# A change to a kernel

A Trainium2 kernel in Tile. Each change is traced through the code before it is run; then its result is given, and at the end why.

## The inputs

From the reference program:

~~~python
D_MODEL = 1024
BATCH = 1
SEQ = 2048
DEPTH = 2
N_A_LAYERS = DEPTH // 2
N_B_LAYERS = DEPTH - N_A_LAYERS
SSM_EXPAND = 2
D_INNER = SSM_EXPAND * D_MODEL
SSM_HEAD_DIM = 64
SSM_HEADS = D_INNER // SSM_HEAD_DIM
SSM_GROUPS = 4
SSM_HPG = SSM_HEADS // SSM_GROUPS
D_STATE = 128
CONV_WIDTH = 4
CONV_CH = D_INNER + 2 * SSM_GROUPS * D_STATE
SSM_IN = D_INNER + CONV_CH + SSM_HEADS
CHUNK = 128
ATT_HEADS = 16
KV_HEADS = 4
HEAD_DIM = 64
Q_PER_KV = ATT_HEADS // KV_HEADS
ATT_WIDTH = ATT_HEADS * HEAD_DIM
KV_WIDTH = KV_HEADS * HEAD_DIM
WINDOW = 128
BLOCK = WINDOW
ROPE_THETA = 10000.0
PLE_DIM = 256
EPS = 1e-6
kernel_name = 'yoco_ssd_swa_sink_hybrid'
_drawn_inputs = setup_inputs
def setup_inputs(seed: int = 0) -> dict:
    key = jax.random.key(seed)
    ks = jax.random.split(key, 24)
    f32 = jnp.float32
    def nrm(k, shape, scale):
        return jax.random.normal(k, shape, f32) * scale
    dt0 = jnp.exp(jax.random.uniform(ks[7], (N_A_LAYERS, SSM_HEADS), f32, np.log(1e-3), np.log(1e-1)))
    offs = jax.random.randint(ks[3], (BATCH, 1), 0, 1024, jnp.int32)
    return {
        'x': nrm(ks[0], (BATCH, SEQ, D_MODEL), 1.0),
        'p': nrm(ks[1], (DEPTH, BATCH, SEQ, PLE_DIM), 1.0),
        'positions': (offs + jnp.arange(SEQ, dtype=jnp.int32)[None, :]).astype(jnp.int32),
        'ssm_norm_w': 1.0 + nrm(ks[2], (N_A_LAYERS, D_MODEL), 0.05),
        'ssm_in_w': nrm(ks[4], (N_A_LAYERS, D_MODEL, SSM_IN), D_MODEL ** -0.5),
        'ssm_conv_w': nrm(ks[5], (N_A_LAYERS, CONV_WIDTH, CONV_CH), CONV_WIDTH ** -0.5),
        'ssm_conv_b': nrm(ks[6], (N_A_LAYERS, CONV_CH), 0.02),
        'ssm_dt_bias': dt0 + jnp.log(-jnp.expm1(-dt0)),
        'ssm_a_log': jnp.log(jax.random.uniform(ks[8], (N_A_LAYERS, SSM_HEADS), f32, 1.0, 16.0)),
        'ssm_d': 1.0 + nrm(ks[9], (N_A_LAYERS, SSM_HEADS), 0.1),
        'ssm_gnorm_w': 1.0 + nrm(ks[10], (N_A_LAYERS, D_INNER), 0.05),
        'ssm_out_w': nrm(ks[11], (N_A_LAYERS, D_INNER, D_MODEL), D_INNER ** -0.5),
        'kv_norm_w': 1.0 + nrm(ks[12], (D_MODEL,), 0.05),
        'kv_w': nrm(ks[13], (D_MODEL, 2 * KV_WIDTH), D_MODEL ** -0.5),
        'k_norm_w': 1.0 + nrm(ks[14], (HEAD_DIM,), 0.05),
        'attn_norm_w': 1.0 + nrm(ks[15], (N_B_LAYERS, D_MODEL), 0.05),
        'attn_in_w': nrm(ks[16], (N_B_LAYERS, D_MODEL, 2 * ATT_WIDTH), D_MODEL ** -0.5),
        'q_norm_w': 1.0 + nrm(ks[17], (N_B_LAYERS, HEAD_DIM), 0.05),
        'attn_sinks': nrm(ks[18], (N_B_LAYERS, ATT_HEADS), 0.5),
        'attn_out_w': nrm(ks[19], (N_B_LAYERS, ATT_WIDTH, D_MODEL), ATT_WIDTH ** -0.5),
        'ple_norm_w': 1.0 + nrm(ks[20], (DEPTH, D_MODEL), 0.05),
        'ple_gate_w': nrm(ks[21], (DEPTH, D_MODEL, D_MODEL), D_MODEL ** -0.5),
        'ple_proj_w': nrm(ks[22], (DEPTH, PLE_DIM, D_MODEL), 0.5 * PLE_DIM ** -0.5),
    }
def setup_inputs(seed=0):
    import zlib
    import numpy as np
    out = dict(_drawn_inputs(seed))
    spreads = {}
    factors = {'ssm_conv_b': 2.765,
     'kv_norm_w': 8.0,
     'k_norm_w': 8.0,
     'attn_norm_w': 8.0,
     'q_norm_w': 8.0,
     'attn_sinks': 200.0,
     'ple_norm_w': 8.0}
    for name, (base, spread) in spreads.items():
        noise = np.random.default_rng([zlib.crc32(name.encode()), seed]).standard_normal(out[name].shape)
        drawn = base * np.exp(spread * noise) if base else spread * noise
        out[name] = __import__('jax').numpy.asarray(drawn.astype(out[name].dtype))
    for name, factor in factors.items():
        out[name] = (out[name] * factor).astype(out[name].dtype)
    return out
~~~

## The kernel

This version passes the check below. Parts that the changes do not touch are left out, as marked.

~~~python
import math
from contextlib import ExitStack
import concourse.bass as bass
import concourse.tile as tile
from concourse import mybir
from concourse.masks import make_identity
from concourse._compat import with_exitstack
F32 = mybir.dt.float32
F32R = mybir.dt.float32r
I32 = mybir.dt.int32
AF = mybir.ActivationFunctionType
ALU = mybir.AluOpType
AX = mybir.AxisListType
PSUM = bass.MemoryType.PSUM
DRAM = bass.MemoryType.DRAM
EPS = 1e-6
NEG = -1.0e30
RSQRT_SEED = 1597463007.0
# ... lines 19 to 31 stand in the diff
    nc = tc.nc
    NB = xT.shape[0]
    T = 512
    NS = NB * 4
# ... lines 36 to 60 stand in the diff
        ti = t.bitcast(I32)
        nc.vector.tensor_scalar(ti, x.bitcast(I32), 1, None, op0=ALU.logical_shift_right)
        nc.vector.tensor_scalar(y.bitcast(I32), ti, -1.0, RSQRT_SEED, op0=ALU.mult, op1=ALU.add)
        for _ in range(3):
            nc.vector.scalar_tensor_tensor(t, y, -0.5, y, op0=ALU.mult, op1=ALU.mult)
# ... lines 66 to 73 stand in the diff
        nc.vector.tensor_scalar(x, rb[:, 0:4], 1.0 / n, EPS, op0=ALU.mult, op1=ALU.add)
        y = rsqrt_newton(pool, x, 4, "rms")
# ... lines 76 to 82 stand in the diff
    class Stream:
        def __init__(self, pool, stage, seq, ahead):
            self.pool, self.stage, self.seq, self.ahead = pool, stage, seq, ahead
            self.ready, self.at = [], 0
        def _load(self):
            i, scale, nk = self.seq[self.at]
            self.at += 1
            raw = self.stage.tile([128, 1024], F32, tag="ws", name=f"ws{self.at}")
            nc.sync.dma_start(raw, wts[i])
            w = self.pool.tile([128, 2, 1024], F32R, tag="w", name=f"w{self.at}")
            if scale is None:
                split(w[:, 0, :], w[:, 1, :], raw)
            else:
                m = 1024 // nk
                for k in range(nk):
                    sl = slice(k * m, k * m + m)
                    sc = scale[:, k : k + 1]
                    nc.scalar.activation(w[:, 0, sl], raw[:, sl], AF.Copy, scale=sc)
                    nc.vector.scalar_tensor_tensor(w[:, 1, sl], raw[:, sl], sc, w[:, 0, sl].bitcast(F32),
                                                   op0=ALU.mult, op1=ALU.subtract)
            self.ready.append(w)
        def get(self, i):
# ... lines 105 to 173 stand in the diff
            t = lambda n: one.tile([128, 128], F32, tag=n, name=n)
            e, s, s2, q = t("spe"), t("sps"), t("sp2"), t("spq")
            dt = one.tile([128, 128], F32, tag="dt", name=f"dt{b}", bufs=2)
# ... lines 177 to 182 left out
            nc.vector.tensor_tensor(s2, s, s, op=ALU.mult)
            nc.vector.tensor_scalar(q, s2, 1.0 / 15, None, op0=ALU.mult)
            for d in (13, 11, 9, 7, 5, 3):
# ... lines 186 to 192 stand in the diff
            nc.tensor.matmul(pm[:, 0:128], tri, dA, start=True, stop=True)
            nc.tensor.matmul(pm[:, 128:256], ones, dA, start=True, stop=True)
            nc.tensor.matmul(pm[:, 256:384], dA, tri, start=True, stop=True)
            ac = one.tile([128, 128], F32, tag="ac", name=f"ac{b}", bufs=2)
# ... lines 197 to 206 left out
            R = one.tile([32, 1024], F32R, tag="R", name=f"R{b}")
            for i in range(2):
                nc.gpsimd.dma_start(R[16 * i : 16 * i + 16].rearrange("q (r i) -> q r i", r=8), at[:, i])
            DT[b] = (dt, ac, wend, cdec, R)
# ... lines 211 to 224 stand in the diff
                ps = gemm()
                raw = tp.tile([128, T + 3], F32, tag="raw", name="raw")
                nc.gpsimd.tensor_copy(raw[:, 0:3], carry[:, ch])
                nc.scalar.copy(raw[:, 3 : T + 3], ps)
                nc.gpsimd.tensor_copy(carry[:, ch], raw[:, T : T + 3])
                acc = tp.tile([128, T], F32, tag="acc", name="acc")
                tap = lambda j: cw[:, 4 * ch + j : 4 * ch + j + 1]
                nc.scalar.activation(acc, ps, AF.Identity, scale=tap(3), bias=cw[:, 96 + ch : 97 + ch])
                for j in (2, 1, 0):
# ... lines 234 to 245 stand in the diff
            for t in (4, 5, 0, 1, 2, 3):
                steps.append(lambda t=t: conv(t))
            for t in range(4):
                steps.append(lambda t=t: zz(t))
            if g == 2 and b + 1 < NB:
                steps.insert(4, lambda: norm_in(b + 1))
            return steps
        def ssd_steps(n):
            b, g = divmod(n, 4)
            xbc, sz = X.pop(n)
            dt, ac, wend, cdec, R = DT[b]
            st8 = {}
            def prep(c):
                cs = slice(c * 128, c * 128 + 128)
# ... lines 260 to 269 stand in the diff
                nc.vector.tensor_tensor(xw, xt, wend[:, col].unsqueeze(2).broadcast_to((128, 8, 64)), op=ALU.mult)
                bt = sp.tile([128, 128], F32, tag="bt", name="bt")
                nc.scalar.copy(bt, bc[:, 0:128])
                cbm = sp.tile([128, 128], F32, tag="cbm", name="cbm")
# ... lines 274 to 276 left out
            def half(c, hf):
                cs = slice(c * 128, c * 128 + 128)
                xdt, xw, bt, cbm, y = st8[c]
                ab = pa.tile([128, 4, 128], F32, tag="abc", name="abc", bufs=2)
# ... lines 281 to 283 left out
                ea = sp.tile([128, 4, 128], F32, tag="ea", name="ea")
                nc.scalar.activation(ea, ab, AF.Exp)
                seg = sp.tile([128, 4, 128], F32, tag="seg", name="seg")
                for h in range(4):
# ... lines 288 to 294 stand in the diff
                        h = 4 * hf + 2 * t + r
                        o = y[64 * r : 64 * r + 64, 2 * hf + t, :]
# ... lines 297 to 301 left out
            def fin(c):
                cs = slice(c * 128, c * 128 + 128)
                col = slice(c * 32 + 8 * g, c * 32 + 8 * g + 8)
                xdt, xw, bt, cbm, y = st8.pop(c)
                st = pa.tile([128, 512], F32, tag="st", name="st")
                nc.tensor.matmul(st, bt, xw.rearrange("p a b -> p (a b)"), start=True, stop=True)
                pv = prev[:, g].rearrange("p (a b) -> p a b", a=8)
                nc.vector.tensor_tensor(pv, pv, cdec[:, col].unsqueeze(2).broadcast_to((128, 8, 64)), op=ALU.mult)
# ... lines 310 to 339 stand in the diff
                if ib >= len(B) or (ia < len(A) and ia * len(B) <= ib * len(A)):
                    A[ia]()
                    ia += 1
                else:
                    B[ib]()
# ... lines 345 to 355 stand in the diff
        pg = sb.enter_context(tc.tile_pool(name="pgb", bufs=3, space=PSUM))
        pa = sb.enter_context(tc.tile_pool(name="pab", bufs=1, space=PSUM))
        def t2k(name, dt=F32):
            return t2.tile([128, T], dt, tag="t2k", name=name)
        mask = bc.tile([128, 256], F32, name="mask")
        nc.gpsimd.memset(mask, 0.0)
        nc.gpsimd.affine_select(out=mask, in_=mask, pattern=[[1, 256]], compare_op=ALU.is_ge, fill=NEG, base=-1,
                                channel_multiplier=-1)
# ... lines 364 to 370 stand in the diff
        nc.vector.tensor_copy(posf, posi)
        csd = dram.tile([2, 128, NS, 32], F32, name="csd")
        cosr = t2k("cosr")[:, 0 : NS * 32].rearrange("p (s f) -> p s f", f=32)
        sinr = t2k("sinr")[:, 0 : NS * 32].rearrange("p (s f) -> p s f", f=32)
# ... lines 375 to 400 left out
        nc.sync.dma_start(csd[0], cosr)
        nc.sync.dma_start(csd[1], sinr)
# ... lines 403 to 467 stand in the diff
                t = 2 * i + j
                ps = pg.tile([128, T], F32, tag="g", name="o1")
                mm3(ps, w, K8[:4], Y1[b], slice(128 * j, 128 * j + 128))
                nc.vector.tensor_tensor(H[b][:, t], ps, H[b][:, t], op=ALU.add)
        class Sq:
            def __init__(self):
                self.acc = None
            def add(self, src):
                if self.acc is None:
                    self.acc = t2.tile([128, T], F32, tag="sqa", name="sqa", bufs=1)
                    nc.scalar.activation(self.acc, src, AF.Square)
                    return
# ... lines 480 to 504 stand in the diff
        def rope_pair(ps, r, cos, sin, s0):
            qn = t2k("qn")
            q4 = qn.rearrange("p (g d) -> p g d", d=64)
            nc.vector.tensor_tensor(q4, ps.rearrange("p s (h d) -> p (s h) d", d=64),
# ... lines 509 to 511 left out
            bcast = lambda x, n: x[:, s0 : s0 + 2].unsqueeze(2).broadcast_to((128, 2, 4, n))
# ... lines 513 to 518 left out
        def tok_unit(a):
            w2 = [ws.get(0) for _ in range(2)]
            res = []
            for sp_ in range(2):
                ps = pg.tile([128, 2, 256], F32, tag="g", name="tk")
                for s in range(2):
                    tok = slice((2 * sp_ + s) * 128, (2 * sp_ + s) * 128 + 128)
                    for k in range(8):
                        w = w2[k // 4].rearrange("p i (k m) -> p i k m", k=4)[:, :, k % 4]
                        for j, (x, y) in enumerate(((0, 0), (0, 1), (1, 0))):
                            nc.tensor.matmul(ps[:, s], a[k][:, x, tok], w[:, y], start=k == 0 and j == 0,
# ... lines 530 to 544 stand in the diff
            raw = bc.tile([128, 2, 4, 32], F32, tag="tabr", name=pre + "r")
            for i in range(2):
                nc.sync.dma_start(raw[:, i], csd[i, :, 4 * b : 4 * b + 4])
            cr, sr = raw[:, 0], raw[:, 1]
# ... lines 549 to 554 left out
        def attention(b, a, qts, oraw):
            par = a % 2
            ph = slice(64 * par, 64 * par + 64)
            for s in range(4):
                qT = qts[s]
                keys = slice(s * 128, s * 128 + 256)
                P = t4.tile([128, 4, 256], F32, tag="t4k", name="P")
                mx = sm.tile([128, 4], F32, tag="mx", name="mx")
                for hh in range(2):
                    sc = pa.tile([128, 2, 256], F32, tag="sc", name="sc", bufs=2)
# ... lines 565 to 571 left out
                sink = vc("sink", 4 * a, 4)
# ... lines 573 to 586 left out
                pv = pa.tile([128, T], F32, tag="pv", name="pv")
                for kh in range(2):
# ... lines 589 to 592 left out
                    nc.scalar.copy(ptS, pt.rearrange("p h q -> p (h q)"))
                    nc.tensor.matmul(pv[ph, :], VV[:, s + kh, 64 * a : 64 * a + 64], ptS, start=kh == 0, stop=kh == 1)
                nc.scalar.copy(oraw[ph, :, s * 128 : s * 128 + 128],
                               pv[ph, :].rearrange("p (h q) -> p h q", h=4))
# ... lines 597 to 633 stand in the diff
                nc.vector.memset(VV[:, 0], 0.0)
            else:
                nc.scalar.copy(KT[:, :, 0:128], KT[:, :, 512:640].bitcast(F32))
# ... lines 637 to 643 stand in the diff
                for j in range(2):
                    nc.scalar.copy(kd[:, :, j], kr)
                kl = t2k("kl", F32R)
# ... lines 647 to 654 left out
                pt = pa.tile([128, 2, 2, 128], F32R, tag="tr", name="klp", bufs=2)
                for s in range(2):
                    for pr in range(2):
                        nc.tensor.transpose(pt[:, pr, s], kl[:, s * 256 + pr * 128 : s * 256 + pr * 128 + 128], identr)
# ... lines 659 to 671 stand in the diff
                    qr = rope_pair(pss[i], r[:, 8 * i : 8 * i + 8], cq, sq, 2 * i)
                    qs = t4.tile([128, 8, 2, 64], F32R, tag="t4k", name="qs")
                    nc.scalar.copy(qs[:, :, hi], qr)
                    nc.vector.tensor_tensor(qs[:, :, lo], qr, qs[:, :, hi].bitcast(F32), op=ALU.subtract)
                    for s in range(2):
# ... lines 677 to 707 stand in the diff
    x = f("x")[0]
    S = x.shape[0]
    NB = S // 512
# ... lines 711 to 714 left out
    xT = chan(x)
    pT = np.stack([chan(p[0]), chan(p[1])])
    pos = np.ascontiguousarray(np.asarray(i["positions"])[0].reshape(S // 128, 128).T)
    def tiles(w, m):
        k, n = w.shape
        a = w.reshape(k // 128, 128, n // m, m).transpose(2, 1, 0, 3)
        nk = k // 128
# ... lines 722 to 725 left out
    cols = []
# ... lines 727 to 740 left out
    vec = np.zeros((128, NV), np.float32)
# ... lines 742 to 764 left out
def kernel(**inputs):
# ... lines 766 to 771 left out
    for n, a in arrays.items():
        feeds[f"in_{n}"] = a
        args.append(nc.dram_tensor(f"in_{n}", a.shape, mybir.dt.from_np(a.dtype), kind="ExternalInput").ap())
    nb = arrays["xT"].shape[0]
    args.append(nc.dram_tensor("out_h", (nb, 128, 8, 512), F32, kind="ExternalOutput").ap())
# ... lines 777 to 780 left out
~~~

## The check

Each version is built for the chip and then run in the instruction-level simulator with its race detector on. The run must end, and the outputs must be finite and agree with the reference within bounds. A version can fail by a data race, a semaphore race, a deadlock, NaN or inf, wrong values, a read of memory that it has not written, or a refusal by the build. The simulator fills memory that was never written with NaN and refuses most reads of bytes that still belong to an earlier tile. Tile gives a tile its slot at its first write; tiles of one tag take their slots in the order in which the code first writes them, while other ready work may be reordered; a deadlock over slots is found when the kernel is built.

## Change 1, to the kernel above

~~~diff
--- before.py
+++ after.py
@@ -19,13 +19,14 @@
 _V = {}
 _off = 0
 for _n, _w in (
-    ("convw", 96), ("convb", 24), ("ssmn", 8), ("plen", 16), ("kvn", 8), ("atn", 8), ("dsk", 16),
-    ("gnw", 16), ("dtb", 1), ("alog", 32), ("sink", 16), ("qnw", 64), ("knw", 64), ("invf", 32),
+    ("convw", 96), ("convb", 24), ("ssmn", 8), ("dsk", 16), ("gnw", 16), ("dtb", 1), ("alog", 32),
+    ("plen", 16), ("kvn", 8), ("atn", 8), ("sink", 16), ("qnw", 64), ("knw", 64), ("invf", 32),
 ):
     _V[_n] = (_off, _off + _w)
     _off += _w
 NV = _off
-WB = 2
+NVA = _V["plen"][0]
+NACT = 20
 W_IN, W_O1, W_O2, W_G0, W_P0, W_KV, W_Q, W_GT, W_AO, W_G1, W_P1, W_END = 0, 40, 48, 56, 64, 66, 70, 78, 86, 94, 102, 104
 @with_exitstack
 def trunk(ctx: ExitStack, tc: tile.TileContext, xT, pT, pos, wts, wdt, vec, out):
@@ -36,25 +37,18 @@
     cst = ctx.enter_context(tc.tile_pool(name="cst", bufs=1))
     dram = ctx.enter_context(tc.tile_pool(name="dram", bufs=1, space=DRAM))
     ydr = [dram.tile([128, 16, T], F32, tag=f"y{b}", name=f"ydr{b}") for b in range(NB)]
-    V = cst.tile([128, NV], F32, name="V")
-    nc.sync.dma_start(V, vec)
+    V = cst.tile([128, NV - NVA], F32, name="V")
+    nc.sync.dma_start(V, vec[:, NVA:])
+    VA = []
     def vc(name, i=0, n=1):
         o = _V[name][0] + i
-        return V[:, o : o + n]
+        return VA[0][:, o : o + n] if o < NVA else V[:, o - NVA : o - NVA + n]
     ident = cst.tile([128, 128], F32, name="ident")
     make_identity(nc, ident)
     identr = cst.tile([128, 128], F32R, name="identr")
     nc.vector.tensor_copy(identr, ident)
     ones = cst.tile([128, 128], F32, name="ones")
     nc.vector.memset(ones, 1.0)
-    tri = cst.tile([128, 128], F32, name="tri")
-    nc.gpsimd.memset(tri, 1.0)
-    nc.gpsimd.affine_select(out=tri, in_=tri, pattern=[[1, 128]], compare_op=ALU.is_ge, fill=0.0,
-                            base=0, channel_multiplier=-1)
-    cw = cst.tile([128, 120], F32, name="cw")
-    nc.vector.tensor_scalar(cw, V[:, _V["convw"][0] : _V["convb"][1]], 0.5, None, op0=ALU.mult)
-    gnw = cst.tile([128, 16], F32, name="gnw")
-    nc.vector.tensor_scalar(gnw, vc("gnw", 0, 16), 0.5, None, op0=ALU.mult)
     def rsqrt_newton(pool, x, n, tag):
         y = pool.tile([128, n], F32, tag=tag + "y", name=tag + "y")
         t = pool.tile([128, n], F32, tag=tag + "t", name=tag + "t")
@@ -66,8 +60,8 @@
             nc.vector.tensor_tensor(t, t, x, op=ALU.mult)
             nc.vector.scalar_tensor_tensor(y, t, 1.5, y, op0=ALU.add, op1=ALU.mult)
         return y
-    def rms_bcast(pool, psum, tag, acc, n):
-        rb = psum.tile([128, T], F32, tag=tag, name="rb")
+    def rms_bcast(pool, psum, tag, acc, n, want_y=False, **kw):
+        rb = psum.tile([128, T], F32, tag=tag, name="rb", **kw)
         for s in range(4):
             nc.tensor.matmul(rb[:, s : s + 1], acc[:, s * 128 : s * 128 + 128], ones[:, 0:1], start=True, stop=True)
         x = pool.tile([128, 4], F32, tag="rmsx", name="rmsx")
@@ -76,7 +70,7 @@
         for s in range(4):
             nc.tensor.matmul(rb[:, s * 128 : s * 128 + 128], y[:, s : s + 1].broadcast_to((128, 128)), ident,
                              start=True, stop=True)
-        return rb
+        return (rb, y) if want_y else rb
     def split(hi, lo, src):
         nc.scalar.activation(hi, src, AF.Copy)
         nc.vector.tensor_tensor(lo, src, hi.bitcast(F32), op=ALU.subtract)
@@ -105,69 +99,120 @@
             while self.at < len(self.seq) and len(self.ready) < 1 + self.ahead:
                 self._load()
             return self.ready.pop(0)
-    def mm3(ps, w, a, ks, first, last, mcol=128):
+    def wview(w, nk):
+        return w.rearrange("p i (k m) -> p i k m", k=nk)
+    def mm3(ps, w, ks, act, cols=slice(0, 128), first=True, last=True):
         n = len(ks)
         for j, (kw, ka) in enumerate(ks):
             for r, (p, q) in enumerate(((0, 0), (0, 1), (1, 0))):
-                nc.tensor.matmul(ps, w[p][:, kw, :], a[q][:, ka, :], start=first and j == 0 and r == 0,
+                nc.tensor.matmul(ps, w[:, p, kw, cols], act[ka][:, q], start=first and j == 0 and r == 0,
                                  stop=last and j == n - 1 and r == 2)
+    K8 = [(k, k) for k in range(8)]
+    wp = ctx.enter_context(tc.tile_pool(name="wp", bufs=3))
+    wst = ctx.enter_context(tc.tile_pool(name="wst", bufs=2))
+    hp = ctx.enter_context(tc.tile_pool(name="hp", bufs=2))
+    ap = ctx.enter_context(tc.tile_pool(name="ap", bufs=NACT))
+    def act_tiles(n, name, dt=F32R):
+        return [ap.tile([128, 2, T], dt, tag="act", name=f"{name}{k}") for k in range(n)]
+    def seq():
+        r = [(W_IN + i, None, 8) for b in range(NB) for i in range(40)]
+        r += [(W_O2 + t, None, 8) for t in range(8)]
+        kvn, atn = vc("kvn", 0, 8), vc("atn", 0, 8)
+        for b in range(NB):
+            nxt = [(W_O1 + i, None, 4) for i in range(4)] if b + 1 < NB else []
+            for t in range(8):
+                if t % 2 == 0:
+                    if b == 0:
+                        r.append((W_O1 + t // 2, None, 4))
+                    r.append((W_O1 + 4 + t // 2, None, 4))
+                if b > 0:
+                    r.append((W_O2 + t, None, 8))
+            for t in range(8):
+                if t % 4 == 0:
+                    r.append((W_P0 + t // 4, None, 2))
+                r.append((W_G0 + t, None, 8))
+            r += nxt[0:2]
+            r += [(W_KV + i, kvn[:, 4 * (i % 2) : 4 * (i % 2) + 4], 4) for i in range(4)]
+            for pr in range(2):
+                r += [(W_Q + 4 * pr + i, atn[:, 4 * (i % 2) : 4 * (i % 2) + 4], 4) for i in range(4)]
+                r += [(W_GT + 4 * pr + i, atn, 8) for i in range(4)]
+            r += nxt[2:4]
+            r += [(W_AO + i, None, 8) for i in range(8)]
+            for t in range(8):
+                if t % 4 == 0:
+                    r.append((W_P1 + t // 4, None, 2))
+                r.append((W_G1 + t, None, 8))
+        return r
+    ws = Stream(wp, wst, seq(), 2)
+    H = {}
+    Y1 = {}
+    def load_h(b):
+        h = hp.tile([128, 8, T], F32, tag="h", name=f"h{b}")
+        for k in range(0, 8, 4):
+            nc.sync.dma_start(h[:, k : k + 4], xT[b, :, k : k + 4])
+        H[b] = h
     with ExitStack() as sa:
-        wp = sa.enter_context(tc.tile_pool(name="wa", bufs=3))
-        wst = sa.enter_context(tc.tile_pool(name="wsa", bufs=2))
-        up = sa.enter_context(tc.tile_pool(name="ua", bufs=1))
-        xp = sa.enter_context(tc.tile_pool(name="xa", bufs=2))
         tp = sa.enter_context(tc.tile_pool(name="ta", bufs=2))
         sp = sa.enter_context(tc.tile_pool(name="sa", bufs=2))
         one = sa.enter_context(tc.tile_pool(name="oa", bufs=1))
         pg = sa.enter_context(tc.tile_pool(name="pga", bufs=2, space=PSUM))
         pa = sa.enter_context(tc.tile_pool(name="paa", bufs=1, space=PSUM))
+        VA.append(one.tile([128, NVA], F32, name="VA"))
+        nc.sync.dma_start(VA[0], vec[:, :NVA])
+        tri = one.tile([128, 128], F32, name="tri")
+        nc.gpsimd.memset(tri, 1.0)
+        nc.gpsimd.affine_select(out=tri, in_=tri, pattern=[[1, 128]], compare_op=ALU.is_ge, fill=0.0,
+                                base=0, channel_multiplier=-1)
+        cw = one.tile([128, 120], F32, name="cw")
+        nc.vector.tensor_scalar(cw, VA[0][:, _V["convw"][0] : _V["convb"][1]], 0.5, None, op0=ALU.mult)
+        gnw = one.tile([128, 16], F32, name="gnw")
+        nc.vector.tensor_scalar(gnw, vc("gnw", 0, 16), 0.5, None, op0=ALU.mult)
         aneg = one.tile([128, 32], F32, name="aneg")
         nc.scalar.activation(aneg, vc("alog", 0, 32), AF.Exp)
         nc.vector.tensor_scalar(aneg, aneg, -1.0, None, op0=ALU.mult)
         sel = one.tile([32, 16], F32R, name="sel")
         nc.vector.tensor_tensor(sel, ident[0:32, 0:16], ident[0:32, 16:32], op=ALU.add)
         dtw = one.tile([128, 2, 8, 32], F32R, name="dtw")
-        dtr = one.tile([128, 8, 32], F32, name="dtr")
+        dtr = wst.tile([128, 1024], F32, tag="ws", name="dtr")[:, 0:256].rearrange("p (k m) -> p k m", k=8)
         nc.sync.dma_start(dtr, wdt)
         split(dtw[:, 0], dtw[:, 1], dtr)
         carry = one.tile([128, 24, 3], F32, name="carry")
         nc.gpsimd.memset(carry, 0.0)
         prev = one.tile([128, 4, 512], F32, name="prev")
         nc.gpsimd.memset(prev, 0.0)
-        ws = Stream(wp, wst, [(W_IN + i, None, 8) for b in range(NB) for i in range(40)], 2)
         U = {}
         DT = {}
-        XS = {}
+        def load_split(views, src):
+            for k, a in enumerate(views):
+                raw = tp.tile([128, T], F32, tag="th", name="ld")
+                nc.sync.dma_start(raw, src[:, k])
+                split(a[:, 0], a[:, 1], raw)
+            return views
         def norm_in(b):
-            x = up.tile([128, 8, T], F32, tag="x", name=f"x{b}")
+            x = hp.tile([128, 8, T], F32, tag="h", name=f"x{b}")
             for k in range(8):
                 nc.sync.dma_start(x[:, k], xT[b, :, k])
-            acc = None
+            acc = tp.tile([128, T], F32, tag="gacc", name="sqa")
             for k in range(8):
+                if k == 0:
+                    nc.scalar.activation(acc, x[:, k], AF.Square)
+                    continue
                 q = tp.tile([128, T], F32, tag="th", name="sq")
                 nc.scalar.activation(q, x[:, k], AF.Square)
-                if acc is None:
-                    acc = tp.tile([128, T], F32, tag="sqa", name="sqa", bufs=1)
-                    nc.gpsimd.tensor_copy(acc, q)
-                else:
-                    nc.gpsimd.tensor_tensor(acc, acc, q, op=ALU.add)
-            rb = rms_bcast(tp, pa, "xt", acc, 1024)
+                nc.gpsimd.tensor_tensor(acc, acc, q, op=ALU.add)
+            rb = rms_bcast(tp, pa, "abc", acc, 1024, bufs=2)
+            u = act_tiles(8, f"u{b}_")
             for k in range(8):
                 nc.vector.scalar_tensor_tensor(x[:, k], x[:, k], vc("ssmn", k), rb, op0=ALU.mult, op1=ALU.mult)
-            XS[b] = x
-        def make_u(b):
-            u = up.tile([128, 2, 8, T], F32R, tag="u", name=f"u{b}")
-            x = XS.pop(b)
             for k in range(8):
-                split(u[:, 0, k], u[:, 1, k], x[:, k])
+                split(u[k][:, 0], u[k][:, 1], x[:, k])
             U[b] = u
         def dt_path(b):
-            make_u(b)
             u = U[b]
             ps = pg.tile([128, T], F32, tag="g", name="dtps")
-            mm3(ps[0:32, :], (dtw[:, 0], dtw[:, 1]), (u[:, 0], u[:, 1]), [(k, k) for k in range(8)], True, True)
-            dts = one.tile([32, T], F32, tag="dts", name="dts")
-            nc.scalar.activation(dts, ps[0:32, :], AF.Identity, bias=V[0:32, _V["dtb"][0] : _V["dtb"][1]])
+            mm3(ps[0:32, :], dtw, K8, u, slice(0, 32))
+            dts = tp.tile([128, T], F32, tag="th", name="dts")[0:32, :]
+            nc.scalar.activation(dts, ps[0:32, :], AF.Identity, bias=VA[0][0:32, _V["dtb"][0] : _V["dtb"][1]])
             pt = pa.tile([128, T], F32, tag="xt", name="dtt")
             for c in range(4):
                 nc.tensor.transpose(pt[:, c * 32 : c * 32 + 32], dts[:, c * 128 : c * 128 + 128], ident[0:32, 0:32])
@@ -186,7 +231,7 @@
                 nc.vector.scalar_tensor_tensor(q, q, 1.0 / d, s2, op0=ALU.add, op1=ALU.mult)
             nc.vector.scalar_tensor_tensor(q, q, 1.0, s, op0=ALU.add, op1=ALU.mult)
             nc.vector.scalar_tensor_tensor(dt, q, 2.0, dt, op0=ALU.mult, op1=ALU.add)
-            dA = t("dA")
+            dA = t("spe")
             nc.vector.tensor_tensor(dA.rearrange("p (c h) -> p c h", c=4), dt.rearrange("p (c h) -> p c h", c=4),
                                     aneg.unsqueeze(1).broadcast_to((128, 4, 32)), op=ALU.mult)
             pm = pa.tile([128, T], F32, tag="xt", name="dtm")
@@ -211,14 +256,12 @@
         X = {}
         def gemm_steps(n):
             b, g = divmod(n, 4)
-            xbc = xp.tile([128, 6, T], F32, tag="xbc", name=f"xbc{n}")
-            sz = xp.tile([128, 4, T], F32, tag="sz", name=f"sz{n}")
+            tl = act_tiles(5, f"x{n}_", F32)
+            xbc, sz = tl[0:3], tl[3:5]
             X[n] = (xbc, sz)
             def gemm():
-                w = ws.get(0)
                 ps = pg.tile([128, T], F32, tag="g", name="g")
-                wk = [w[:, i].rearrange("p (k m) -> p k m", k=8) for i in range(2)]
-                mm3(ps, wk, (U[b][:, 0], U[b][:, 1]), [(k, k) for k in range(8)], True, True)
+                mm3(ps, wview(ws.get(0), 8), K8, U[b])
                 return ps
             def conv(t):
                 ch = (4 * g + t) if t < 4 else (16 + g if t == 4 else 20 + g)
@@ -234,12 +277,12 @@
                     nc.vector.scalar_tensor_tensor(acc, raw[:, j : j + T], tap(j), acc, op0=ALU.mult, op1=ALU.add)
                 th = tp.tile([128, T], F32, tag="th", name="th")
                 nc.scalar.activation(th, acc, AF.Tanh)
-                nc.vector.scalar_tensor_tensor(xbc[:, t], th, 1.0, acc, op0=ALU.add, op1=ALU.mult)
+                nc.vector.scalar_tensor_tensor(xbc[t // 2][:, t % 2], th, 1.0, acc, op0=ALU.add, op1=ALU.mult)
             def zz(t):
                 ps = gemm()
                 th = tp.tile([128, T], F32, tag="th", name="th")
                 nc.scalar.activation(th, ps, AF.Tanh, scale=0.5)
-                nc.vector.scalar_tensor_tensor(sz[:, t], th, 1.0, ps, op0=ALU.add, op1=ALU.mult)
+                nc.vector.scalar_tensor_tensor(sz[t // 2][:, t % 2], th, 1.0, ps, op0=ALU.add, op1=ALU.mult)
             steps = []
             if g == 0:
                 steps.append(lambda: dt_path(b))
@@ -260,10 +303,10 @@
                 col = slice(c * 32 + 8 * g, c * 32 + 8 * g + 8)
                 xt = pa.tile([128, 8, 64], F32, tag="xt", name="xt")
                 for t in range(4):
-                    nc.tensor.transpose(xt[:, 2 * t : 2 * t + 2].rearrange("p a b -> p (a b)"), xbc[:, t, cs], ident)
+                    nc.tensor.transpose(xt[:, 2 * t : 2 * t + 2].rearrange("p a b -> p (a b)"), xbc[t // 2][:, t % 2, cs], ident)
                 bc = pa.tile([128, 256], F32, tag="bc", name="bc")
-                nc.tensor.transpose(bc[:, 0:128], xbc[:, 4, cs], ident)
-                nc.tensor.matmul(bc[:, 128:256], xbc[:, 4, cs], xbc[:, 5, cs], start=True, stop=True)
+                nc.tensor.transpose(bc[:, 0:128], xbc[2][:, 0, cs], ident)
+                nc.tensor.matmul(bc[:, 128:256], xbc[2][:, 0, cs], xbc[2][:, 1, cs], start=True, stop=True)
                 xdt = sp.tile([128, 8, 64], F32, tag="xdt", name="xdt")
                 nc.vector.tensor_tensor(xdt, xt, dt[:, col].unsqueeze(2).broadcast_to((128, 8, 64)), op=ALU.mult)
                 xw = sp.tile([128, 8, 64], F32, tag="xw", name="xw")
@@ -288,7 +331,7 @@
                     hc = c * 32 + 8 * g + 4 * hf + h
                     nc.scalar.activation(seg[:, h], ab[:, h], AF.Relu, scale=-1.0, bias=ac[:, hc : hc + 1])
                 nc.scalar.activation(seg, seg, AF.Exp, scale=-1.0)
-                nc.vector.tensor_tensor(ea, ea, xbc[:, 5, cs].unsqueeze(1).broadcast_to((128, 4, 128)), op=ALU.mult)
+                nc.vector.tensor_tensor(ea, ea, xbc[2][:, 1, cs].unsqueeze(1).broadcast_to((128, 4, 128)), op=ALU.mult)
                 nc.vector.tensor_tensor(seg, seg, cbm.unsqueeze(1).broadcast_to((128, 4, 128)), op=ALU.mult)
                 for t in range(2):
                     for r in range(2):
@@ -310,30 +353,41 @@
                 nc.vector.tensor_tensor(prev[:, g], st, prev[:, g], op=ALU.add)
                 yt = sp.tile([128, 4, 128], F32, tag="yt", name="yt", bufs=1)
                 for t in range(4):
-                    nc.vector.scalar_tensor_tensor(yt[:, t], xbc[:, t, cs], vc("dsk", 4 * g + t), y[:, t],
+                    nc.vector.scalar_tensor_tensor(yt[:, t], xbc[t // 2][:, t % 2, cs], vc("dsk", 4 * g + t), y[:, t],
                                                    op0=ALU.mult, op1=ALU.add)
-                nc.vector.tensor_tensor(sz[:, :, cs], yt, sz[:, :, cs], op=ALU.mult)
                 q = sp.tile([128, 4, 128], F32, tag="q", name="q", bufs=1)
-                nc.scalar.activation(q, sz[:, :, cs], AF.Square)
+                for t in range(2):
+                    nc.vector.tensor_tensor(sz[t][:, :, cs], yt[:, 2 * t : 2 * t + 2], sz[t][:, :, cs], op=ALU.mult)
+                    nc.scalar.activation(q[:, 2 * t : 2 * t + 2], sz[t][:, :, cs], AF.Square)
                 nc.gpsimd.tensor_tensor(q[:, 0:2], q[:, 0:2], q[:, 2:4], op=ALU.add)
                 if c == 0:
-                    st8["acc"] = sp.tile([128, T], F32, tag="gacc", name="gacc")
+                    st8["acc"] = tp.tile([128, T], F32, tag="gacc", name="gacc")
                 nc.gpsimd.tensor_tensor(st8["acc"][:, cs], q[:, 0], q[:, 1], op=ALU.add)
             def gn():
-                rb = rms_bcast(tp, pa, "xt", st8["acc"], 2048)
+                rb = rms_bcast(tp, pa, "abc", st8["acc"], 2048, bufs=2)
                 for t in range(4):
-                    nc.vector.scalar_tensor_tensor(sz[:, t], sz[:, t], gnw[:, 4 * g + t : 4 * g + t + 1], rb,
+                    v = sz[t // 2][:, t % 2]
+                    nc.vector.scalar_tensor_tensor(v, v, gnw[:, 4 * g + t : 4 * g + t + 1], rb,
                                                    op0=ALU.mult, op1=ALU.mult)
-                nc.sync.dma_start(ydr[b][:, 4 * g : 4 * g + 4, :], sz)
+                    if t % 2:
+                        nc.sync.dma_start(ydr[b][:, 4 * g + t - 1 : 4 * g + t + 1, :], sz[t // 2])
             steps = []
             for c in range(4):
                 steps += [lambda c=c: prep(c), lambda c=c: half(c, 0), lambda c=c: half(c, 1), lambda c=c: fin(c)]
             steps.append(gn)
             return steps
+        def tail_steps():
+            load_h(0)
+            h, y2 = H[0], act_tiles(8, "y2_")
+            def step(t):
+                ps = pg.tile([128, T], F32, tag="g", name="o")
+                mm3(ps, wview(ws.get(0), 8), K8, y2)
+                nc.vector.tensor_tensor(h[:, t], ps, h[:, t], op=ALU.add)
+            return [lambda: load_split(y2, ydr[0][:, 8:16, :])] + [lambda t=t: step(t) for t in range(8)]
         norm_in(0)
         NU = NB * 4
         for n in range(NU + 1):
-            A = gemm_steps(n) if n < NU else []
+            A = gemm_steps(n) if n < NU else tail_steps()
             B = ssd_steps(n - 1) if n > 0 else []
             ia = ib = 0
             while ia < len(A) or ib < len(B):
@@ -345,11 +399,7 @@
                     ib += 1
     with ExitStack() as sb:
         bc = sb.enter_context(tc.tile_pool(name="cb", bufs=1))
-        wp = sb.enter_context(tc.tile_pool(name="wb", bufs=3))
-        wst = sb.enter_context(tc.tile_pool(name="wsb", bufs=WB))
-        hp = sb.enter_context(tc.tile_pool(name="hb", bufs=2))
-        ap = sb.enter_context(tc.tile_pool(name="ab", bufs=12))
-        op = sb.enter_context(tc.tile_pool(name="ob", bufs=1))
+        yp = sb.enter_context(tc.tile_pool(name="yp", bufs=1))
         t2 = sb.enter_context(tc.tile_pool(name="t2", bufs=5))
         t4 = sb.enter_context(tc.tile_pool(name="t4", bufs=2))
         sm = sb.enter_context(tc.tile_pool(name="sm", bufs=2))
@@ -364,7 +414,7 @@
         nc.gpsimd.affine_select(out=mask, in_=mask, pattern=[[-1, 256]], compare_op=ALU.is_ge, fill=NEG, base=128,
                                 channel_multiplier=1)
         nqk = bc.tile([128, 128], F32, name="nqk")
-        nc.vector.tensor_scalar(nqk, V[:, _V["qnw"][0] : _V["knw"][1]], -1.0, None, op0=ALU.mult)
+        nc.vector.tensor_scalar(nqk, vc("qnw", 0, 128), -1.0, None, op0=ALU.mult)
         posi = bc.tile([128, NS], I32, name="posi")
         nc.sync.dma_start(posi, pos)
         posf = bc.tile([128, NS], F32, name="posf")
@@ -403,65 +453,16 @@
         KT = bc.tile([128, 4, 640], F32R, name="KT")
         KL = bc.tile([128, 2, 640], F32R, name="KL")
         VV = bc.tile([128, 5, 256], F32, name="VV")
-        def seq():
-            r = [(W_O1 + i, None, 4) for i in range(4)]
-            kvn, atn = vc("kvn", 0, 8), vc("atn", 0, 8)
-            for b in range(NB):
-                nxt = [(W_O1 + i, None, 4) for i in range(4)] if b + 1 < NB else []
-                for t in range(8):
-                    if t % 2 == 0:
-                        r.append((W_O1 + 4 + t // 2, None, 4))
-                    r.append((W_O2 + t, None, 8))
-                r += nxt[0:1]
-                for t in range(8):
-                    if t % 4 == 0:
-                        r.append((W_P0 + t // 4, None, 2))
-                    r.append((W_G0 + t, None, 8))
-                r += nxt[1:2]
-                r += [(W_KV + i, kvn[:, 4 * (i % 2) : 4 * (i % 2) + 4], 4) for i in range(4)]
-                for pr in range(2):
-                    r += [(W_Q + 4 * pr + i, atn[:, 4 * (i % 2) : 4 * (i % 2) + 4], 4) for i in range(4)]
-                    r += [(W_GT + 4 * pr + i, atn, 8) for i in range(4)]
-                r += nxt[2:3]
-                r += [(W_AO + i, None, 8) for i in range(8)]
-                r += nxt[3:4]
-                for t in range(8):
-                    if t % 4 == 0:
-                        r.append((W_P1 + t // 4, None, 2))
-                    r.append((W_G1 + t, None, 8))
-            return r
-        ws = Stream(wp, wst, seq(), 2)
-        H = {}
-        Y1 = {}
         def load_split(views, src):
             for k, a in enumerate(views):
                 raw = t2k("raw")
                 nc.sync.dma_start(raw, src[:, k])
                 split(a[:, 0], a[:, 1], raw)
             return views
-        def act_tiles(n, name):
-            return [ap.tile([128, 2, T], F32R, tag="act", name=f"{name}{k}") for k in range(n)]
-        def big_tile(name):
-            o = op.tile([128, 2, 8, T], F32R, tag="o", name=name)
-            return o, [o[:, :, k] for k in range(8)]
-        def wview(w, nk):
-            return w.rearrange("p i (k m) -> p i k m", k=nk)
-        def mm3(ps, w, ks, act, cols=slice(0, 128), first=True, last=True):
-            n = len(ks)
-            for j, (kw, ka) in enumerate(ks):
-                for r, (p, q) in enumerate(((0, 0), (0, 1), (1, 0))):
-                    nc.tensor.matmul(ps, w[:, p, kw, cols], act[ka][:, q], start=first and j == 0 and r == 0,
-                                     stop=last and j == n - 1 and r == 2)
-        K8 = [(k, k) for k in range(8)]
         def gemm(a):
             ps = pg.tile([128, T], F32, tag="g", name="g")
             mm3(ps, wview(ws.get(0), 8), K8, a)
             return ps
-        def start_block(b):
-            h = hp.tile([128, 8, T], F32, tag="h", name=f"h{b}")
-            for k in range(0, 8, 4):
-                nc.sync.dma_start(h[:, k : k + 4], xT[b, :, k : k + 4])
-            H[b], Y1[b] = h, load_split(act_tiles(4, "y1_"), ydr[b][:, 0:4, :])
         def out1(b, i):
             w = wview(ws.get(0), 4)
             for j in range(2):
@@ -480,25 +481,35 @@
                 q = t2k("sq")
                 nc.scalar.activation(q, src, AF.Square)
                 nc.gpsimd.tensor_tensor(self.acc, self.acc, q, op=ALU.add)
-        def ple(b, layer, fill, sqn, emit):
+        def feed(t, src, u, sq, w=None):
+            if w is None:
+                split(u[t][:, 0], u[t][:, 1], src)
+            else:
+                nc.scalar.activation(u[t][:, 0], src, AF.Copy, scale=w)
+                nc.vector.scalar_tensor_tensor(u[t][:, 1], src, w, u[t][:, 0].bitcast(F32),
+                                               op0=ALU.mult, op1=ALU.subtract)
+            sq.add(src)
+        def rms(sq):
+            rb, y = rms_bcast(sm, pa, "pv", sq.acc, 1024, want_y=True)
+            rs = t2.tile([128, T], F32, tag="rbs", name="rbs", bufs=1)
+            nc.scalar.copy(rs, rb)
+            return rs, y
+        def load_p(b, layer):
+            return load_split([t4.tile([128, 2, T], F32R, tag="t4k", name=f"p{k}") for k in range(2)], pT[layer, b])
+        def ple(b, u, p, sq, emit):
             h = H[b]
-            rb = rms_bcast(sm, pa, "pv", sqn.acc, 1024)
-            u = act_tiles(8, "u")
-            for k in range(8):
-                raw = t2k("un")
-                nc.vector.scalar_tensor_tensor(raw, h[:, k], vc("plen", 8 * layer + k), rb,
-                                               op0=ALU.mult, op1=ALU.mult)
-                split(u[k][:, 0], u[k][:, 1], raw)
-            p = load_split([t4.tile([128, 2, T], F32R, tag="t4k", name=f"p{k}") for k in range(2)], pT[layer, b])
-            fill()
+            rs = None
             for t in range(8):
                 if t % 4 == 0:
                     pw = wview(ws.get(0), 2)
-                pp = pg.tile([128, T], F32, tag="g", name="pp")
+                pp = pa.tile([128, T], F32, tag="sc", name="pp", bufs=2)
                 mm3(pp, pw, K8[:2], p, slice(128 * (t % 4), 128 * (t % 4) + 128))
                 g = gemm(u)
+                if rs is None:
+                    rs, _ = rms(sq)
                 th = t2k("th")
-                nc.scalar.activation(th, g, AF.Tanh, scale=0.5)
+                nc.vector.tensor_tensor(th, g, rs, op=ALU.mult)
+                nc.scalar.activation(th, th, AF.Tanh, scale=0.5)
                 nc.vector.scalar_tensor_tensor(th, th, 1.0, pp, op0=ALU.add, op1=ALU.mult)
                 nc.vector.scalar_tensor_tensor(h[:, t], th, 0.5, h[:, t], op0=ALU.mult, op1=ALU.add)
                 emit(t)
@@ -530,15 +541,20 @@
                                              stop=k == 7 and j == 2)
                 res.append(ps)
             return res
-        def head_rms(pss):
+        def head_rms(pss, y, y2):
             ssq = sm.tile([128, 16], F32, tag="ssq", name="ssq")
             for i, ps in enumerate(pss):
                 q = t2k("hsq")
                 nc.scalar.activation(q, ps.rearrange("p s d -> p (s d)"), AF.Square)
                 nc.vector.tensor_reduce(ssq[:, 8 * i : 8 * i + 8], q.rearrange("p (g d) -> p g d", d=64), axis=AX.X,
                                         op=ALU.add)
+            v = lambda x: x.rearrange("p (s h) -> p s h", s=4)
+            bcast = lambda x: x.unsqueeze(2).broadcast_to((128, 4, 4))
+            nc.vector.tensor_tensor(v(ssq), v(ssq), bcast(y2), op=ALU.mult)
             nc.vector.tensor_scalar(ssq, ssq, 1.0 / 64, EPS, op0=ALU.mult, op1=ALU.add)
-            return rsqrt_newton(sm, ssq, 16, "hr")
+            r = rsqrt_newton(sm, ssq, 16, "hr")
+            nc.vector.tensor_tensor(v(r), v(r), bcast(y), op=ALU.mult)
+            return r
         def tables(b, w, nw, pre):
             cos = bc.tile([128, 4, 64], F32, tag="tabc", name=pre + "c")
             sin = bc.tile([128, 4, 64], F32, tag="tabs", name=pre + "s")
@@ -597,37 +613,44 @@
         mask0 = t2k("mask0")[:, 0:256]
         nc.gpsimd.affine_select(out=mask0, in_=mask, pattern=[[1, 256]], compare_op=ALU.is_ge, fill=NEG, base=-128,
                                 channel_multiplier=0)
-        start_block(0)
-        for i in range(4):
-            out1(0, i)
+        def y_tiles(name):
+            return act_tiles(4, name)
         for b in range(NB):
             h = H[b]
-            q2 = load_split(act_tiles(4, "q2_"), ydr[b][:, 4:8, :])
-            y2 = load_split(big_tile("y2")[1], ydr[b][:, 8:16, :])
-            sqn = Sq()
+            if b == 0:
+                y1 = load_split(act_tiles(4, "y1_"), ydr[b][:, 0:4, :])
+            else:
+                y2 = load_split(act_tiles(8, "y2_"), ydr[b][:, 8:16, :])
+            q2 = load_split(y_tiles("q2_"), ydr[b][:, 4:8, :])
+            p = load_p(b, 0)
+            sqn, u2 = Sq(), act_tiles(8, "u2_")
             for t in range(8):
                 if t % 2 == 0:
+                    w1 = wview(ws.get(0), 4) if b == 0 else None
                     wq = wview(ws.get(0), 4)
+                cols = slice(128 * (t % 2), 128 * (t % 2) + 128)
                 ps = pg.tile([128, T], F32, tag="g", name="o2")
-                mm3(ps, wq, K8[:4], q2, slice(128 * (t % 2), 128 * (t % 2) + 128), last=False)
-                mm3(ps, wview(ws.get(0), 8), K8, y2, first=False)
+                mm3(ps, wq, K8[:4], q2, cols, last=False)
+                if b == 0:
+                    mm3(ps, w1, K8[:4], y1, cols, first=False)
+                else:
+                    mm3(ps, wview(ws.get(0), 8), K8, y2, first=False)
                 nc.vector.tensor_tensor(h[:, t], ps, h[:, t], op=ALU.add)
-                sqn.add(h[:, t])
-            if b + 1 < NB:
-                start_block(b + 1)
+                feed(t, h[:, t], u2, sqn, vc("plen", t))
             def fill(i):
                 if b + 1 < NB:
                     out1(b + 1, i)
-            sq3 = Sq()
-            ple(b, 0, lambda: fill(0), sqn, lambda t: sq3.add(h[:, t]))
-            rb = rms_bcast(sm, pa, "pv", sq3.acc, 1024)
-            u3 = act_tiles(8, "u3_")
-            for k in range(8):
-                raw = t2k("un")
-                nc.vector.tensor_tensor(raw, h[:, k], rb, op=ALU.mult)
-                split(u3[k][:, 0], u3[k][:, 1], raw)
+            sq3, u3 = Sq(), act_tiles(8, "u3_")
+            ple(b, u2, p, sqn, lambda t: feed(t, h[:, t], u3, sq3))
+            if b + 1 < NB:
+                load_h(b + 1)
+                Y1[b + 1] = load_split(y_tiles("y1_"), ydr[b + 1][:, 0:4, :])
+            fill(0)
+            fill(1)
+            rs, yr = rms(sq3)
+            yr2 = sm.tile([128, 4], F32, tag="yr2", name="yr2")
+            nc.vector.tensor_tensor(yr2, yr, yr, op=ALU.mult)
             ck, sk = tables(b, vc("knw", 0, 64), nqk[:, 64:128], "k")
-            fill(1)
             if b == 0:
                 nc.scalar.activation(KT[:, :, 0:128], ones.unsqueeze(1).broadcast_to((128, 4, 128)), AF.Copy, scale=0.0)
                 nc.scalar.activation(KL[:, :, 0:128], ones.unsqueeze(1).broadcast_to((128, 2, 128)), AF.Copy, scale=0.0)
@@ -637,7 +660,7 @@
                 nc.scalar.copy(KL[:, :, 0:128], KL[:, :, 512:640].bitcast(F32))
                 nc.scalar.copy(VV[:, 0], VV[:, 4])
             pss = tok_unit(u3)
-            r = head_rms(pss)
+            r = head_rms(pss, yr, yr2)
             for i in range(2):
                 kr = rope_pair(pss[i], r[:, 8 * i : 8 * i + 8], ck, sk, 2 * i)
                 kd = t4.tile([128, 8, 2, 64], F32R, tag="t4k", name="kd")
@@ -659,13 +682,13 @@
                 c0 = (1 + 2 * i) * 128
                 nc.scalar.copy(KL[:, :, c0 : c0 + 256], pt.rearrange("p r s t -> p r (s t)").bitcast(F32))
             pss = tok_unit(u3)
-            for i in range(2):
-                nc.scalar.copy(VV[:, 1 + 2 * i : 3 + 2 * i], pss[i])
+            for s in range(4):
+                nc.scalar.activation(VV[:, 1 + s], pss[s // 2][:, s % 2], AF.Copy, scale=yr[:, s : s + 1])
             cq, sq = tables(b, vc("qnw", 0, 64), nqk[:, 0:64], "q")
-            ot, o = big_tile("o")
+            o = act_tiles(8, "o")
             def qunit(a):
                 pss = tok_unit(u3)
-                r = head_rms(pss)
+                r = head_rms(pss, yr, yr2)
                 qts = []
                 hi, lo = (0, 1) if a % 2 == 0 else (1, 0)
                 for i in range(2):
@@ -677,31 +700,33 @@
                         pt = pa.tile([128, 4, 128], F32R, tag="tr", name="qtp", bufs=2)
                         for h_ in range(4):
                             nc.tensor.transpose(pt[:, h_], qs[:, 4 * s + h_].rearrange("p j d -> p (j d)"), identr)
-                        qT = t2.tile([128, 4, 128], F32R, tag="qT", name="qT", bufs=3)
+                        qT = t2.tile([128, 4, 128], F32R, tag="qT", name="qT", bufs=2)
                         nc.scalar.copy(qT, pt.bitcast(F32))
                         qts.append(qT)
                 return qts
             for pr in range(2):
-                oraw = op.tile([128, 4, T], F32, tag="oraw", name="oraw")
+                oraw = yp.tile([128, 4, T], F32, tag="oraw", name="oraw")
                 for a in (2 * pr, 2 * pr + 1):
                     qts = qunit(a)
                     attention(b, a, qts, oraw)
                 for r in range(4):
                     g = gemm(u3)
+                    tg = t2k("tg")
+                    nc.vector.tensor_tensor(tg, g, rs, op=ALU.mult)
                     th = t2k("th")
-                    nc.scalar.activation(th, g, AF.Tanh, scale=0.5)
-                    nc.vector.scalar_tensor_tensor(th, th, 1.0, g, op0=ALU.add, op1=ALU.mult)
+                    nc.scalar.activation(th, tg, AF.Tanh, scale=0.5)
+                    nc.vector.scalar_tensor_tensor(th, th, 1.0, tg, op0=ALU.add, op1=ALU.mult)
                     nc.vector.scalar_tensor_tensor(th, th, 0.5, oraw[:, r], op0=ALU.mult, op1=ALU.mult)
                     split(o[4 * pr + r][:, 0], o[4 * pr + r][:, 1], th)
+            p = load_p(b, 1)
             fill(2)
-            sq4 = Sq()
+            fill(3)
+            sq4, u4 = Sq(), act_tiles(8, "u4_")
             for t in range(8):
                 ps = gemm(o)
                 nc.vector.tensor_tensor(h[:, t], ps, h[:, t], op=ALU.add)
-                sq4.add(h[:, t])
-            def emit(t):
-                nc.sync.dma_start(out[b, :, t], h[:, t])
-            ple(b, 1, lambda: fill(3), sq4, emit)
+                feed(t, h[:, t], u4, sq4, vc("plen", 8 + t))
+            ple(b, u4, p, sq4, lambda t: nc.sync.dma_start(out[b, :, t], h[:, t]))
 def prepare(i):
     import numpy as np
     f = lambda n: np.asarray(i[n], np.float32) if np.asarray(i[n]).dtype != np.float32 else np.asarray(i[n])
~~~

### Trace

1. Hunks in order.
   - `_V` is reordered. `NVA = _V["plen"][0]`, `NACT = 20`. V is split into V (cst) and VA (phase A).
   - `rms_bcast` gains `want_y` and `**kw`.
   - `mm3`, the weight stream, `hp` and `ap` (tag "act", 20 slots) move to the outer scope, with one `seq()` for both phases.
   - In phase A, `norm_in` now takes 8 "act" tiles and splits at once. `make_u` is gone, `dA` shares tag "spe", `dts` is in "th", and xbc/sz become 3 + 2 "act" tiles per unit.
   - `ssd_steps` indexing follows, `gacc` moves to `tp`, and `tail_steps` does block 0's second projection half.
   - In phase B, norms are applied after the GEMMs (`feed`, `rms`, `head_rms`), y/q/u/o tiles come from "act", and qT has 2 slots.

2. Vector columns. Widths before `plen`: 96+24+8+16+16+1+32 = 193 = NVA. The total is 401, so V holds 208 columns. `vc("kvn")` and `vc("atn")` inside `seq()` lie above 193 and read V, so the empty VA is never indexed there. `vc("qnw", 0, 128)` covers qnw and knw, which stay adjacent. `VA.append` precedes `vc("gnw")`, `vc("alog")`, `vc("ssmn")` and `vc("dsk")`. Names resolve.

3. Weight order. Phase A takes 40 W_IN per block, then 8 W_O2 in the tail. In block 0 of phase B, W_O1+t//2 is w1 (ydr 0:4) and W_O1+4+t//2 is wq (ydr 4:8), popped in that order. In `ple`, pw is popped before each group of gates. `fill(0)`, `fill(1)` match `nxt[0:2]`, and `fill(2)`, `fill(3)` match `nxt[2:4]` before W_AO. The order agrees. `dtr` takes one "ws" slot before the first stream load and its reads end after the split, so it releases.

4. dA under tag "spe", one slot. Do readers of `e` remain after dA's first write? The last printed series lines use q, s, s2 and dt. Lines 177 to 182 are left out, but they stand before dA, and no printed line after dA names `e`. No fault is visible.

5. Scale folding. `u2` carries h·w, and the per-token factor rs multiplies the GEMM result. For queries and keys, ssq·y²/64 + EPS is formed before the Newton step and r is multiplied by y. For values, `scale=yr[:, s : s + 1]` is per token on partitions, matching `pss[s // 2][:, s % 2]`. Algebraically the same.

6. Space, phase A. Outer: cst 832+3·512 = 2368; wp 24576; wst 8192; hp 32768; ap 20·4096 = 81920; sum 149824. tp: th, acc, gacc 4096 each, raw 4160, small tiles 192, giving 16640. sp printed: 22528. one, printed: 800+512+480+64+128+64+2048+288+8192+2048+1024+1024+4096 = 20768. That gives 209760 against about 208 KiB = 212992. wend, cdec and at stand in left-out lines, so the total cannot be formed exactly, and no refusal follows from printed lines.

7. Slots of "act", phase A start. `norm_in(0)` writes u0: 8 slots. Unit 0 writes x0: 5, total 13. Unit 1 writes x1: 5, total 18, while `ssd_steps(0)` runs and then frees x0's 5. At the start of n=2 the live set is u0 (8) + x1 (5) = 13.

8. Unit n=2 (b=0, g=2). The step list is conv(4), conv(5), conv(0), conv(1), then `steps.insert(4, lambda: norm_in(b + 1))`, then conv(2), conv(3), zz(0..3). conv(4) first writes `xbc[2]` and conv(0) first writes `xbc[0]`: 15 live. `norm_in(1)` now does `u = act_tiles(8, ...)` and `split(u[k][:, 0], u[k][:, 1], x[:, k])` for eight k. The removed `make_u` ran this split only in `dt_path` of the next block. Five u1 tiles find slots; do the other three ever?

9. `ssd_steps(1)` interleaves with this unit, of the "act" tiles reads only x1, and asks for no new "act" slot. It can run to its end and its DMAs, freeing 5. Then u1 is complete: u0 8 + u1 8 + x2's two tiles = 18, two slots free. This point closes.

10. Continue the unit. conv(2) first writes `xbc[1]`: 19. zz(0) first writes `sz[0]`: 20. zz(2) executes `scalar_tensor_tensor(sz[t // 2][:, t % 2], ...)` with t//2 = 1, the first write of `sz[1]`: the 21st tile with `NACT = 20`. Which of the twenty can be freed without it?

11. u0. Its last readers are unit 3's ten GEMMs, `mm3(ps, wview(ws.get(0), 8), K8, U[b])`. They need PSUM tag "g", which has `bufs=2`. zz(2)'s ps is still to be read by the blocked write, and zz(3)'s ps likewise, since it writes `sz[1][:, 1]`. Both banks stay held, so conv(4) of unit 3 gets no bank for its GEMM. Its `xbc[2]` would also come behind `sz[1]` in first-write order. u0 is not freed.

12. u1. Its readers are `dt_path(1)` and block 1's GEMMs. Their first PSUM write is `ps = pg.tile(... name="dtps")`, later on the same tag "g". Not freed.

13. x2. Could `ssd_steps(2)`, being otherwise ready, run ahead and free an xbc tile? prep and half need no sz. fin(0), however, executes `tensor_tensor(sz[t][:, :, cs], yt[...], sz[t][:, :, cs])` for t = 1, which needs zz(2) and zz(3). `yt` has `bufs=1` and stays held by that instruction, so fin(1) cannot write its own yt. y's tile() line is left out. Its slices are the per-head outputs `o`, so taken as a matmul output it sits in PSUM. Printed tags there use g 2, xt 1, bc 1, abc 2, st 1 = 7 of 8 banks, so y has at most one. The y of c=1 waits for fin(1)'s yt, so the halves of c=2 and c=3 cannot run. `xbc[0]`, `xbc[1]` and `xbc[2]` all have c=3 readers, and `sz[0]` is still to be used by the later fins. None is freed.

14. So all twenty slots wait on the 21st tile. Could u1 be written later instead? Tiles of one tag are first written in code order, and u1's splits stand before conv(2), so no reordering helps. At g=3 the count would be 21 again, but zz(3)'s GEMM could take the second bank and free u0; g=2 has no such exit.

15. Phase B "act" counts, briefly. For b > 0, y2 8 + q2 4 + u2 8 = 20. During attention, u3 8 + o 8 + next y1 4 = 20, and fill(2), fill(3) read y1 before u4 is written. These fit exactly. The 20 suits phase B, not phase A's overlap of two u sets with a unit.

16. Weighing. Scaling, weight order and vector offsets hold. The slot cycle in unit 2 is certain on every schedule that keeps the tag's order, and it is found while the kernel is built. The remaining doubt is an unseen size making space fail first, or a y placement other than inferred. Forecast: a deadlock over the "act" slots.

Verdict before the run: it deadlocks (chance of passing: 7 in 100).

### Result

The version deadlocked.

~~~text
DeadlockException: Deadlock detected!
Tile raw_2390 (needed by I-2391, InstTensorCopy from kernel.py::270) is waiting for a slot of tag 'raw' (without tag= or offset=, a tile's tag is its name) of pool 'ta' (bufs=2); all of that tag's slots are held by raw_2232, raw_2311.
Tile h0_11848 (needed by I-11849, InstDMACopy from kernel.py::152) is waiting for a slot of tag 'h' of pool 'hp' (bufs=2); all of that tag's slots are held by x2_4710, x3_7719.
Tile x2_4_1401 (needed by I-2097, InstTensorScalarPtr from kernel.py::285) is waiting for a slot of tag 'act' of pool 'ap' (bufs=20); all of that tag's slots are held by u0_0_181, u0_1_182, u0_2_183, u0_3_184, u0_4_185, u0_5_186, u0_6_187, u0_7_188, u1_0_1757, u1_1_1758, u1_2_1759, u1_3_1760, u1_4_1761, u1_5_1762, u1_6_1763, u1_7_1764, x2_0_1397, x2_1_1398, x2_2_1399, x2_3_1400.
Tile g_2202 (needed by I-2208, InstMatmult from kernel.py::108) is waiting for a slot of tag 'g' (without tag= or offset=, a tile's tag is its name) of pool 'pga' (bufs=2); all of that tag's slots are held by g_2065, g_2134.
Tile w34_2284 (needed by I-2285, InstActivation from kernel.py::75) is waiting for a slot of tag 'w' of pool 'wp' (bufs=3); all of that tag's slots are held by w31_2068, w32_2137, w33_2205.
Tile ws36_2440 (needed by I-2441, InstDMACopy from kernel.py::85) is waiting for a slot of tag 'ws' of pool 'wst' (bufs=2); all of that tag's slots are held by ws34_2282, ws35_2361.
Tile yt_2547 (needed by I-2548, InstTensorScalarPtr from kernel.py::356) is waiting for a slot of tag 'yt' (without tag= or offset=, a tile's tag is its name) of pool 'sa' (bufs=1); all of that tag's slots are held by yt_2347.
Tile ea_2759 (needed by I-2760, InstActivation from kernel.py::328) is waiting for a slot of tag 'ea' (without tag= or offset=, a tile's tag is its name) of pool 'sa' (bufs=2); all of that tag's slots are held by ea_2620, ea_2640.
[cut]
~~~

## Trying a fix

Steps 8 to 14 found it. x2_4_1401 is `sz[1]` of unit 2, refused by tag 'act': the 20 slots hold eight u0, eight u1 and x2_0 to x2_3. g_2065 and g_2134 fill tag 'g'. The repair must keep u1 behind u0's last GEMM.

~~~diff
--- before.py
+++ after.py
@@ -291,6 +291,6 @@
             for t in range(4):
                 steps.append(lambda t=t: zz(t))
-            if g == 2 and b + 1 < NB:
-                steps.insert(4, lambda: norm_in(b + 1))
+            if g == 3 and b + 1 < NB:
+                steps.append(lambda: norm_in(b + 1))
             return steps
         def ssd_steps(n):
~~~

At the end of unit 3, u0, x2 and x3 take 8 + 5 + 5 = 18 slots, and every GEMM on u0 already stands before u1's first write. Releasing u0 leaves ten slots for eight tiles. Tag "gacc" then holds the sums of `ssd_steps(2)` and `norm_in`, two of two. No space is added. What remains is a fault that the deadlock hid, such as phase B's exact fits at 20 or the two "qT" slots; both appear to drain. Chance of passing: 82 in 100.

The patched version passed the check.

The run confirms that the slot cycle is gone and that no fault hidden behind it fails the check; the patched version was not run on a chip. The patch cures the fault without undoing the shared pool. It gives up `norm_in`'s place amid unit 2: its loads, sums and scaling now stand at the end of unit 3. Deferring only `act_tiles` and the splits would be another place to mend. The sentence of the try that the repair must keep u1 behind u0's last GEMM is too strict: the run shows that this order is enough, not that it is needed, and by step 14 the GEMM of zz(3) in unit 3 could still release u0 while `sz[1]` waits.

## Why change 1 failed

The deciding rule is stated with the check: tiles of one tag are first written in the order of the code, and a deadlock over slots is found when the kernel is built. Before the change, `make_u` wrote u from `dt_path`, behind the previous block's GEMMs, into the pool `ua`. The tiles of xbc and sz had slots of their own in `xa`, so a waiting u could not hold theirs.

On a chip. The build stops while the instructions are being ordered, so no program exists and nothing reaches a chip.

The trace in hindsight. The forecast was right. Step 10 decided it, and steps 11 to 13 showed that none of the twenty slots could be released; the message agrees with them. The doubt about space in step 16 is settled by the patched version, which has the same pools, tags and tile sizes and passed. Steps 4 and 6 rested partly on left-out lines, and step 13 inferred the placement of y from its use. Its words that the halves of c=2 cannot run are too wide: the message lists `ea_2620` and `ea_2640`, created after `yt_2547` of fin(1), as holding slots, so the halves of c=2 had begun and could not finish. The conclusion of the step is unchanged. The failing build did not get as far as the phase B counts of step 15; the patched version passed with those lines unchanged. Step 14's remark on g=3, with the insertion before the last GEMMs of the unit, was not tested, since the patch puts `norm_in` behind them.

To carry over. When a change moves the first writes of a large tile set earlier into a shared tag, count the live slots at each later first write in code order, and at the overflow check whether the readers that would free a slot need a slot of another tag, here PSUM 'g', that the blocked instructions already hold, or depend in any other way on the blocked write, for example through a tile of the same tag that comes behind it.
